# A change to a kernel

A Trainium2 kernel in Tile. Each change is traced through the code before it is run; then its result is given, and at the end why.

## The inputs

From the reference program:

~~~python
D_MODEL = 2048
BATCH = 1
SEQ = 256
DEPTH = 1
HEAD_DIM = 128
N_HEADS_SB = (D_MODEL // HEAD_DIM) // 2
N_HEADS_DSA = (D_MODEL // HEAD_DIM) - N_HEADS_SB
SB_WIDTH = N_HEADS_SB * HEAD_DIM
DSA_WIDTH = N_HEADS_DSA * HEAD_DIM
IDX_HEADS = 16
IDX_DIM = 64
TOPK_MAX = 256
ROPE_THETA = 500000.0
ROPE_FRACTION = 4
D_FF = 5504
CONV_WIDTH = 3
Q_BLOCK = 128
EPS = 1e-6
NEG_BIG = -1e30
COL_SIZES = (
    SB_WIDTH, SB_WIDTH, SB_WIDTH,
    DSA_WIDTH, HEAD_DIM, HEAD_DIM,
    IDX_HEADS * IDX_DIM, IDX_DIM,
    IDX_HEADS,
)
IN_COLS = sum(COL_SIZES)
SPLIT_POINTS = tuple(int(v) for v in np.cumsum(COL_SIZES)[:-1])
kernel_name = "hybrid_sb_dsa_convffn_adaln"
_first_inputs = setup_inputs
_narrow_inputs = setup_inputs
~~~

The reference program's inputs, by name, type and shape:

~~~text
x: float32 [1, 256, 2048]
c: float32 [1, 2048]
positions: int32 [1, 256]
w_ada: float32 [1, 2048, 12288]
b_ada: float32 [1, 12288]
norm1_g: float32 [1, 2048]
w_in: float32 [1, 2048, 5456]
sb_norm_g: float32 [1, 1024]
dsa_norm_g: float32 [1, 1024]
w_out: float32 [1, 2048, 2048]
norm2_g: float32 [1, 2048]
w_up: float32 [1, 2048, 11008]
conv_w: float32 [1, 3, 11008]
conv_b: float32 [1, 11008]
w_down: float32 [1, 5504, 2048]
final_norm_g: float32 [2048]
~~~

## The kernel

This version passes the check below. Parts that the changes do not touch are left out, as marked.

~~~python
import math
from contextlib import ExitStack
import numpy as np
import concourse.bass as bass
import concourse.tile as tile
from concourse import mybir
from concourse._compat import with_exitstack
F32 = mybir.dt.float32
F32R = mybir.dt.float32r
BF16 = mybir.dt.bfloat16
I32 = mybir.dt.int32
AF = mybir.ActivationFunctionType
ALU = mybir.AluOpType
AX = mybir.AxisListType
PSUM = bass.MemoryType.PSUM
P = 128
D = 2048
S = 256
NT = 2
KT = 16
HD = 128
NH = 8
IH = 16
ID = 64
FF = 5504
FT = 43
EPS = 1e-6
NEG = -1e30
QS = HD ** -0.5
IS = (IH ** -0.5) * (ID ** -0.5)
THETA = 500000.0
A2W = 336
PB, PN1, PN2, PSG, PDG, PCW, PCB, PC, PGF = 0, 96, 112, 128, 136, 144, 402, 488, 504
PW = 520
R = {"B0": (1.0,), "V0": (1.0,), "qk0": (1.0,), "A1": (0.8,), "B1": (0.5, 0), "V1": (0.5, 0.5), "qk1": (0.2, 1.8),
     "O0": (0.8,), "O1": (0.8,), "U0": (2.0,), "U": (0.7,), "late": 12}
@with_exitstack
def layer(ctx: ExitStack, tc: tile.TileContext, a, out):
    nc = tc.nc
    V, A, T, DMA = nc.vector, nc.scalar, nc.tensor, nc.sync
    cp = ctx.enter_context(tc.tile_pool(name="cp", bufs=1))
    wp = ctx.enter_context(tc.tile_pool(name="wp", bufs=1))
    def b8(shape, dt, name):
        return wp.tile(shape, dt, name=name, tag="b8", bufs=17)
    def s2(shape, dt, name):
        return wp.tile(shape, dt, name=name, tag="s2", bufs=3)
    def sm(n, name):
        return wp.tile([P, n], F32, name=name, tag="sm", bufs=8)
    psum_pool = [None]
    def ps(name, dt=F32, tag="ps"):
        pool, bufs = psum_pool[0]
        return pool.tile([P, 512], dt, name=name, tag=tag, bufs=bufs[tag])
    par = cp.tile([P, PW], F32, name="par")
    DMA.dma_start(out=par, in_=a["par"])
    ident = cp.tile([P, P], F32, name="ident")
    DMA.dma_start(out=ident, in_=a["ident"])
    posi = cp.tile([P, NT], I32, name="posi")
    DMA.dma_start(out=posi, in_=a["pos"])
    xT = [b8([P, 8, S], F32, f"xT{i}") for i in range(2)]
    for i in range(4):
        DMA.dma_start(out=xT[i // 2][:, (i % 2) * 4:(i % 2) * 4 + 4, :], in_=a["xT"][:, 4 * i:4 * i + 4, :])
    cst = cp.tile([P, P + 24], F32, name="cst")
# ... lines 63 to 67 left out
    sbm = cp.tile([P, 384], BF16, name="sbm")
    V.tensor_copy(out=sbm, in_=mk)
    mk = s2([P, S], F32, "mk1")
    DMA.dma_start(out=mk, in_=a["cm"])
    cm = cp.tile([P, S], BF16, name="cm")
    V.tensor_copy(out=cm, in_=mk)
    identb = cp.tile([P, P], BF16, name="identb")
    V.tensor_copy(out=identb, in_=ident)
    nones = cp.tile([P, P], F32, name="nones")
    V.memset(nones, -1.0)
    epsc = cp.tile([P, 1], F32, name="epsc")
    V.memset(epsc, EPS)
    mod = cp.tile([P, 96], F32, name="mod")
    amul = cp.tile([P, 32], F32, name="amul")
    def rb(name):
        return wp.tile([P, S], F32, name=name, tag="rb", bufs=2)
    def rms_b(nss, width, y, name):
        l = s2([P, S], F32, name + "l")
        A.activation(l, nss, AF.Ln, scale=-1.0 / width, bias=epsc)
        v = s2([P, S], F32, name + "v")
        V.tensor_scalar(out=v, in0=nss, scalar1=-1.0 / width, scalar2=EPS, op0=ALU.mult, op1=ALU.add)
        A.activation(y, l, AF.Exp, scale=-0.5)
        V.scalar_tensor_tensor(out=l, in0=y, scalar=-0.5, in1=y, op0=ALU.mult, op1=ALU.mult)
        V.tensor_tensor(out=l, in0=l, in1=v, op=ALU.mult)
        V.scalar_tensor_tensor(out=y, in0=l, scalar=1.5, in1=y, op0=ALU.add, op1=ALU.mult)
    def load(src, n, name):
        w = wp.tile([P, 2048], F32, name=name, tag="raw", bufs=4)
        DMA.dma_start(out=w[:, 0:n], in_=src)
        return w
    def split(w, off, n, name):
        wh = wp.tile([P, 1024], F32R, name=name + "h", tag="wh", bufs=3)
        wl = wp.tile([P, 1024], F32R, name=name + "l", tag="wl", bufs=3)
        A.copy(out=wh[:, 0:n], in_=w[:, off:off + n])
        V.tensor_tensor(out=wl[:, 0:n], in0=w[:, off:off + n], in1=wh[:, 0:n].bitcast(F32), op=ALU.subtract)
        return wh, wl
    def nat(pt, xh, xl, wh, wl, first, last):
        T.matmul(pt, lhsT=xh, rhs=wh, start=first, stop=False)
        T.matmul(pt, lhsT=xh, rhs=wl, start=False, stop=False)
        T.matmul(pt, lhsT=xl, rhs=wh, start=False, stop=last)
    def trn(pt, xh, xl, wh, wl, first, last):
        T.matmul(pt, lhsT=wh, rhs=xh, start=first, stop=False)
        T.matmul(pt, lhsT=wh, rhs=xl, start=False, stop=False)
        T.matmul(pt, lhsT=wl, rhs=xh, start=False, stop=last)
    ctx1 = ExitStack()
    pool1 = ctx1.enter_context(tc.tile_pool(name="psA", bufs=8, space=PSUM))
    psum_pool[0] = (pool1, {"ps": 8})
    csil = cp.tile([P, KT], F32, name="csil")
    A.activation(csil, par[:, PC:PC + KT], AF.Silu)
    scb = b8([P, D], F32, "scb")
    for g in range(4):
        pt = ps(f"cb{g}")
        for j in range(4):
            k = 4 * g + j
            T.transpose(pt[:, j * P:(j + 1) * P], csil[:, k:k + 1].to_broadcast([P, P]), ident)
        A.copy(out=scb[:, g * 512:(g + 1) * 512], in_=pt)
    def ada_pe(j0, q, st={}):
        if q == 0:
            st[j0] = ps(f"ap{j0}", tag=ptag[0])
        pt = st[j0]
        w = load(a["wg"][(j0 - 32) // 4, q], 2048, f"wg{j0}{q}")
        for j in range(4):
            k = 4 * q + j
            T.matmul(pt[32 * j:32 * j + 32, :], lhsT=csil[:, k:k + 1].to_broadcast([P, 32]),
                     rhs=w[:, j * 512:(j + 1) * 512], start=q == 0, stop=q == 3)
        if q < 3:
            return
        rw = s2([P, 512], F32, f"rw{j0}")
        A.copy(out=rw, in_=pt)
        pt = ps(f"aq{j0}", tag=ptag[0])
        for j in range(4):
            T.transpose(pt[:, j * P:(j + 1) * P], rw[:, j * P:(j + 1) * P], ident)
        V.tensor_reduce(out=mod[:, j0:j0 + 4], in_=pt.rearrange("p (n r c) -> p n r c", n=4, r=4)[:, :, :, 0],
                        axis=AX.X, op=ALU.add)
    ptag = ["ps"]
    def ada(j):
        w = load(a["wa"][j], 2048, f"wa{j}")
        V.scalar_tensor_tensor(out=w, in0=w, scalar=1.0, in1=scb, op0=ALU.mult, op1=ALU.mult,
                               accum_out=mod[:, j:j + 1])
    ws = b8([P, D], F32, "ws")
    sq1 = [b8([P, 8, S], F32, f"sq1{i}") for i in range(2)]
    for i in range(4):
        sl = (i // 2, slice((i % 2) * 4, (i % 2) * 4 + 4))
        A.activation(sq1[sl[0]][:, sl[1], :], xT[sl[0]][:, sl[1], :], AF.Square)
    for i in range(1, 4):
        V.tensor_tensor(out=sq1[0][:, 0:4, :], in0=sq1[0][:, 0:4, :],
                        in1=sq1[i // 2][:, (i % 2) * 4:(i % 2) * 4 + 4, :], op=ALU.add)
    V.tensor_tensor(out=sq1[0][:, 0:2, :], in0=sq1[0][:, 0:2, :], in1=sq1[0][:, 2:4, :], op=ALU.add)
    pt = ps("ss1")
    for i in range(2):
        T.matmul(pt[:, 0:S], lhsT=nones, rhs=sq1[0][:, i, :], start=i == 0, stop=i == 1)
    r1 = ws[:, 1792:2048]
    rms_b(pt[:, 0:S], D, r1, "r1")
    b2 = cp.tile([P, KT], F32, name="b2")
    V.tensor_scalar(out=b2, in0=par[:, PB + 64:PB + 80], scalar1=1.0, scalar2=None, op0=ALU.add)
    b1 = cp.tile([P, KT], F32, name="b1")
    V.tensor_scalar(out=b1, in0=par[:, PB + 16:PB + 32], scalar1=1.0, scalar2=None, op0=ALU.add)
    posf = cp.tile([P, NT], F32, name="posf")
    V.tensor_copy(out=posf, in_=posi)
    ang = sm(48, "ang")
    for t in range(NT):
        V.tensor_scalar(out=ang[:, t * 24:(t + 1) * 24], in0=invf, scalar1=posf[:, t:t + 1], scalar2=None, op0=ALU.mult)
    MAGIC = 1.5 * 2.0 ** 23
    kk = sm(48, "kk")
    V.tensor_scalar(out=kk, in0=ang, scalar1=1.0 / (2 * math.pi), scalar2=MAGIC, op0=ALU.mult, op1=ALU.add)
    V.tensor_scalar(out=kk, in0=kk, scalar1=MAGIC, scalar2=None, op0=ALU.subtract)
    kh = sm(48, "kh")
    V.tensor_scalar(out=kh, in0=kk, scalar1=1.0 / 2048, scalar2=MAGIC, op0=ALU.mult, op1=ALU.add)
    V.tensor_scalar(out=kh, in0=kh, scalar1=MAGIC, scalar2=2048.0, op0=ALU.subtract, op1=ALU.mult)
    kl = sm(48, "kl")
    V.tensor_tensor(out=kl, in0=kk, in1=kh, op=ALU.subtract)
# ... lines 178 to 181 left out
        p_ = math.floor(rem * 2.0 ** bits) / 2.0 ** bits
        parts.append(p_)
        rem -= p_
    for p_ in parts:
# ... lines 186 to 188 left out
    V.tensor_scalar(out=sang, in0=ang, scalar1=-math.pi + 1e-6, scalar2=math.pi - 1e-6, op0=ALU.max, op1=ALU.min)
# ... lines 190 to 192 left out
    V.tensor_scalar(out=cang, in0=ang, scalar1=-1.0, scalar2=None, op0=ALU.mult)
    V.tensor_tensor(out=cang, in0=cang, in1=ang, op=ALU.max)
    V.tensor_scalar(out=cang, in0=cang, scalar1=-1.0, scalar2=math.pi / 2, op0=ALU.mult, op1=ALU.add)
# ... lines 196 to 198 left out
    tc.add_manual_dep(pre.ins, last_sin.ins.name,
# ... lines 200 to 209 left out
    def rope(x, t, H, rd, o, name):
        h = rd // 2
        u = s2([P, H, rd], F32, name + "u")
        v = s2([P, H, rd], F32, name + "v")
        c = rc[:, t:t + 1, o:o + rd].to_broadcast([P, H, rd])
        V.tensor_tensor(out=u, in0=x, in1=c, op=ALU.mult)
        s0 = rs[:, t:t + 1, o:o + h].to_broadcast([P, H, h])
        s1 = rs[:, t:t + 1, o + h:o + rd].to_broadcast([P, H, h])
        V.tensor_tensor(out=v[:, :, 0:h], in0=x[:, :, h:rd], in1=s0, op=ALU.mult)
        V.tensor_tensor(out=v[:, :, h:rd], in0=x[:, :, 0:h], in1=s1, op=ALU.mult)
        V.tensor_tensor(out=x, in0=u, in1=v, op=ALU.add)
    def modulate(dh, dl, x, am, rb, sh, name):
        h = s2([P, S], F32, name)
        V.scalar_tensor_tensor(out=h, in0=x, scalar=am, in1=rb, op0=ALU.mult, op1=ALU.mult)
        A.activation(dh, h, AF.Identity, bias=sh)
        V.scalar_tensor_tensor(out=dl, in0=h, scalar=sh, in1=dh.bitcast(F32), op0=ALU.add, op1=ALU.subtract)
    hh = [None, None]
    hl = [None, None]
    def h_alloc(i):
        hh[i] = b8([P, 8, S], F32R, f"hh{i}")
        hl[i] = b8([P, 8, S], F32R, f"hl{i}")
    def h_make(k):
        i, j = k // 8, k % 8
        V.scalar_tensor_tensor(out=amul[:, k:k + 1], in0=mod[:, 16 + k:17 + k], scalar=b1[:, k:k + 1],
                               in1=par[:, PN1 + k:PN1 + k + 1], op0=ALU.add, op1=ALU.mult)
        sh = mod[:, k:k + 1]
        V.tensor_tensor(out=sh, in0=sh, in1=par[:, PB + k:PB + k + 1], op=ALU.add)
        modulate(hh[i][:, j, :], hl[i][:, j, :], xT[i][:, j, :], amul[:, k:k + 1], r1, sh, f"h{k}")
    qix = b8([P, NT, 1024], F32, "qix")
    qds = b8([P, NT, 1024], F32, "qds")
    a2 = ws[:, 0:NT * A2W].rearrange("p (t n) -> p t n", t=NT)
    kixT, kdsT, sqs = (ws[:, 768 + i * S:768 + (i + 1) * S] for i in range(3))
    vsb = b8([P, NT, 1024], F32, "vsb")
    qk = [b8([P, 8, S], F32, f"qk{i}") for i in range(2)]
    def put(half, dst, src, scale=1.0):
        if half == 0:
            if scale == 1.0:
                A.copy(out=dst, in_=src)
            else:
                A.mul(out=dst, in_=src, mul=scale)
        elif scale == 1.0:
            V.tensor_tensor(out=dst, in0=src, in1=dst, op=ALU.add)
        else:
            V.scalar_tensor_tensor(out=dst, in0=src, scalar=scale, in1=dst, op0=ALU.mult, op1=ALU.add)
    pending = []
    pend_pe = []
    credit = [0.0, 0.0]
    def pump(*rates):
        for i, l in enumerate((pending, pend_pe)[:len(rates)]):
            credit[i] += rates[i]
            while credit[i] >= 1.0 and l:
                credit[i] -= 1.0
                l.pop(0)()
    def flush(*ls):
        for l in ls:
            while l:
                l.pop(0)()
        credit[:] = 0.0, 0.0
    def do_A(half):
        acc = [[ps(f"A{half}{g}{t}") for t in range(NT)] for g in range(4)]
        for j in range(8):
            k = half * 8 + j
            if half == 0:
                ada(16 + k)
                ada(k)
            w = load(a["wA"][k], 2048, f"wA{k}")
            h_make(k)
            if half == 1:
                pump(*R["A1"])
            for p_ in range(2):
                wh, wl = split(w, p_ * 1024, 1024, f"wA{k}{p_}")
                for c in range(2):
                    for t in range(NT):
                        nat(acc[2 * p_ + c][t], hh[half][:, j, t * P:(t + 1) * P], hl[half][:, j, t * P:(t + 1) * P],
                            wh[:, c * 512:(c + 1) * 512], wl[:, c * 512:(c + 1) * 512], j == 0, j == 7)
        for g in range(4):
            for t in range(NT):
                if g < 2:
                    put(half, qix[:, t, g * 512:(g + 1) * 512], acc[g][t])
                else:
                    put(half, qds[:, t, (g - 2) * 512:(g - 1) * 512], acc[g][t], QS)
    def do_A2(half):
        acc = [ps(f"B{half}{t}", tag=ptag[0]) for t in range(NT)]
        for q in range(2):
            w = load(a["wA2"][half * 2 + q], 4 * A2W, f"wA2{half}{q}")
            pump(*R["B%d" % half])
            for p_ in range(2):
                wh, wl = split(w, p_ * 2 * A2W, 2 * A2W, f"wA2{half}{q}{p_}")
                for jj in range(2):
                    j = q * 4 + p_ * 2 + jj
                    for t in range(NT):
                        nat(acc[t][:, 0:A2W], hh[half][:, j, t * P:(t + 1) * P], hl[half][:, j, t * P:(t + 1) * P],
                            wh[:, jj * A2W:(jj + 1) * A2W], wl[:, jj * A2W:(jj + 1) * A2W], j == 0, j == 7)
        for t in range(NT):
            put(half, a2[:, t, :], acc[t][:, 0:A2W])
    def do_V(half, g):
        acc = [ps(f"V{half}{g}{t}", tag=ptag[0]) for t in range(NT)]
        for q in range(2):
            pump(*R["V%d" % half])
            w = load(a["wV"][g, half * 2 + q], 2048, f"wV{half}{g}{q}")
            for p_ in range(2):
                wh, wl = split(w, p_ * 1024, 1024, f"wV{half}{g}{q}{p_}")
                for jj in range(2):
                    j = q * 4 + p_ * 2 + jj
                    for t in range(NT):
                        nat(acc[t], hh[half][:, j, t * P:(t + 1) * P], hl[half][:, j, t * P:(t + 1) * P],
                            wh[:, jj * 512:(jj + 1) * 512], wl[:, jj * 512:(jj + 1) * 512], j == 0, j == 7)
        for t in range(NT):
            put(half, vsb[:, t, g * 512:(g + 1) * 512], acc[t])
    def do_QK(half, h):
        w = load(a["wQK"][half, h], 2048, f"wQK{half}{h}")
        acc = ps(f"QK{half}{h}", tag=ptag[0])
        for p_ in range(2):
            wh, wl = split(w, p_ * 1024, 1024, f"wQK{half}{h}{p_}")
            for j in range(8):
                trn(acc[:, p_ * S:(p_ + 1) * S], hh[half][:, j, :], hl[half][:, j, :],
                    wh[:, j * P:(j + 1) * P], wl[:, j * P:(j + 1) * P], j == 0, j == 7)
        dst = qk[h // 4]
        put(half, dst[:, (h % 4) * 2, :], acc[:, 0:S], QS)
        put(half, dst[:, (h % 4) * 2 + 1, :], acc[:, S:2 * S])
    h_alloc(0)
    do_A(0)
    for k in range(8, 16):
        pending.append(lambda k=k: ada(16 + k))
        pending.append(lambda k=k: ada(k))
    do_A2(0)
    for g in range(2):
        do_V(0, g)
    for h in range(NH):
        do_QK(0, h)
        pump(*R["qk0"])
    flush(pending)
    for j in range(32, 48, 4):
        for q in range(4):
            pend_pe.append(lambda j=j, q=q: ada_pe(j, q))
            for k in ((j - 32) + q, ):
                pending.append(lambda k=k: ada(64 + k))
                pending.append(lambda k=k: ada(48 + k))
    h_alloc(1)
    do_A(1)
    do_A2(1)
    ctx1.close()
    ctx2 = ExitStack()
    pool2 = ctx2.enter_context(tc.tile_pool(name="psB", bufs=4, space=PSUM))
    psum_pool[0] = (pool2, {"acc": 4, "att": 4})
    ptag[0] = "acc"
    for t in range(NT):
        rope(a2[:, t, 0:ID].rearrange("p (h d) -> p h d", h=1)[:, :, 0:16], t, 1, 16, 32, f"ki{t}")
        rope(qix[:, t, :].rearrange("p (h d) -> p h d", d=ID)[:, :, 0:16], t, IH, 16, 32, f"qi{t}")
    kd = s2([P, NT, P], F32, "kd")
    pt = ps("kixp", tag="att")
    for t in range(NT):
        V.tensor_copy(out=kd[:, t, 0:ID], in_=a2[:, t, 0:ID])
        V.tensor_copy(out=kd[:, t, ID:P], in_=a2[:, t, 0:ID])
        T.transpose(pt[:, t * P:(t + 1) * P], kd[:, t, :], ident)
    A.copy(out=kixT, in_=pt[:, 0:S])
    wix = cp.tile([P, NT, IH], F32, name="wix")
    V.tensor_scalar(out=wix, in0=a2[:, :, ID:ID + IH], scalar1=IS, scalar2=None, op0=ALU.mult)
# ... lines 368 to 370 left out
            pt = ps(f"qixp{t}{g}", tag="att")
# ... lines 372 to 375 left out
    def sc_t(L, name):
        sc_n[0] += 1
        return scw[:, sc_n[0] - 1, 0:L]
    mb = [None, None]
    for t in range(NT):
        L = P * (t + 1)
# ... lines 382 to 386 left out
                pt = ps(f"rel{t}{g}{par_}", tag="att")
# ... lines 388 to 407 left out
        V.tensor_tensor(out=sacc[0], in0=sacc[0], in1=sacc[1], op=ALU.add)
# ... lines 409 to 415 left out
        V.tensor_scalar(out=mb[t], in0=cur, scalar1=-2e38, scalar2=NEG, op0=ALU.is_gt, op1=ALU.mult)
        V.tensor_tensor(out=mb[t], in0=mb[t], in1=cmt, op=ALU.add)
# ... lines 418 to 420 left out
    pt = ps("kdsp", tag="att")
    for t in range(NT):
        T.transpose(pt[:, t * P:(t + 1) * P], a2[:, t, 80:80 + HD], ident)
    A.copy(out=kdsT, in_=pt[:, 0:S])
    qdsT = b8([P, 8, S], F32, "qdsT")
    for t in range(NT):
        for g in range(2):
            pt = ps(f"qdsp{t}{g}", tag="att")
            for j in range(4):
                T.transpose(pt[:, j * P:(j + 1) * P], qds[:, t, (4 * g + j) * P:(4 * g + j + 1) * P], ident)
            A.copy(out=qdsT[:, 4 * g:4 * g + 4, t * P:(t + 1) * P], in_=pt.rearrange("p (k t) -> p k t", k=4))
    od = b8([P, NH, S], F32, "od")
    pss = ps("pss", tag="att")
    for t in range(NT):
        L = P * (t + 1)
        npb = 512 // L
        pr = b8([P, NH, L], F32, f"p{t}")
        pT = b8([P, t + 1, NH, P], F32, f"pT{t}")
        for g in range(NH // npb):
            pt = ps(f"lg{t}{g}", tag="att")
            pv = pt.rearrange("p (n l) -> p n l", n=npb)
# ... lines 442 to 459 left out
                pt = ps(f"pp{t}{s_}{g}", tag="att")
# ... lines 461 to 463 left out
        for g in range(2):
            pt = ps(f"av{t}{g}", tag="att")
            pv = pt.rearrange("p (k t) -> p k t", k=4)
            for s_ in range(t + 1):
                T.matmul(pv, lhsT=a2[:, s_, 80 + HD:80 + 2 * HD], rhs=pT[:, s_, 4 * g:4 * g + 4, :],
                         start=s_ == 0, stop=s_ == t)
            A.copy(out=od[:, 4 * g:4 * g + 4, t * P:(t + 1) * P], in_=pv)
    dsq = b8([P, NH, S], F32, "dsq")
    A.activation(dsq, od, AF.Square)
    for w_ in (4, 2):
        V.tensor_tensor(out=dsq[:, 0:w_, :], in0=dsq[:, 0:w_, :], in1=dsq[:, w_:2 * w_, :], op=ALU.add)
    for i in range(2):
        T.matmul(pss[:, 0:S], lhsT=nones, rhs=dsq[:, i, :], start=i == 0, stop=i == 1)
    rdb = rb("rds")
    rms_b(pss[:, 0:S], NH * HD, rdb, "rds")
    odh = b8([P, NH, S], F32R, "odh")
    odl = b8([P, NH, S], F32R, "odl")
    def norm_o(o, rb, pg, oh, ol, name):
        for h in range(NH):
            og = s2([P, S], F32, f"{name}{h}")
            V.scalar_tensor_tensor(out=og, in0=o[:, h, :], scalar=par[:, pg + h:pg + h + 1], in1=rb,
                                   op0=ALU.mult, op1=ALU.mult)
            A.copy(out=oh[:, h, :], in_=og)
            V.tensor_tensor(out=ol[:, h, :], in0=og, in1=oh[:, h, :].bitcast(F32), op=ALU.subtract)
    norm_o(od, rdb, PDG, odh, odl, "ogd")
    os_ = b8([P, NH, S], F32, "os")
    def sb_head(h):
        q = qk[h // 4][:, (h % 4) * 2, :]
        k = qk[h // 4][:, (h % 4) * 2 + 1, :]
        pt = ps(f"z{h}", tag="att")
        z = pt[:, 0:384]
        T.matmul(z, lhsT=identb, rhs=sbm, start=True, stop=False)
        T.matmul(z[:, 0:S], lhsT=k[:, 0:P], rhs=q, start=False, stop=False)
        T.matmul(z[:, S:384], lhsT=k[:, P:S], rhs=q[:, P:S], start=False, stop=True)
        zs = s2([P, 384], F32, f"zs{h}")
        A.copy(out=zs, in_=z)
        e = s2([P, 384], F32, f"e{h}")
        A.activation(e, z, AF.Abs)
        A.activation(e, e, AF.Exp, scale=-1.0)
        A.activation(e, e, AF.Ln, bias=1.0)
        V.scalar_tensor_tensor(out=e, in0=z, scalar=0.0, in1=e, op0=ALU.max, op1=ALU.add)
        pt = ps(f"u{h}", tag="att")
        T.matmul(pt[:, 0:384], lhsT=negu, rhs=e, start=True, stop=False)
        T.matmul(pt[:, P:S], lhsT=nones, rhs=e[:, S:384], start=False, stop=True)
        w = zs
        V.tensor_tensor(out=w, in0=pt[:, 0:384], in1=zs, op=ALU.add)
        A.activation(w, w, AF.Exp)
        po = ps(f"o{h}", tag="att")
        T.matmul(po[:, 0:S], lhsT=vsb[:, 0, h * P:(h + 1) * P], rhs=w[:, 0:S], start=True, stop=False)
        T.matmul(po[:, P:S], lhsT=vsb[:, 1, h * P:(h + 1) * P], rhs=w[:, S:384], start=False, stop=True)
        A.copy(out=os_[:, h, :], in_=po[:, 0:S])
        if h == 0:
            A.activation(sqs, po[:, 0:S], AF.Square)
        else:
            sq = s2([P, S], F32, f"sq{h}")
            A.activation(sq, po[:, 0:S], AF.Square)
            V.tensor_tensor(out=sqs, in0=sqs, in1=sq, op=ALU.add)
    for g in range(2):
        do_V(1, g)
    for h in range(NH):
        do_QK(1, h)
        pump(*R["qk1"])
        sb_head(h)
    flush(pend_pe)
    V.tensor_tensor(out=mod[:, 32:48], in0=mod[:, 32:48], in1=par[:, PB + 32:PB + 48], op=ALU.add)
    def do_O(acc, m, s, xh, xl):
        w = load(a["wO"][m, s], 2048, f"wO{m}{s}")
        for p_ in range(2):
            wh, wl = split(w, p_ * 1024, 1024, f"wO{m}{s}{p_}")
            for j in range(8):
                trn(acc[:, p_ * S:(p_ + 1) * S], xh[:, j, :], xl[:, j, :], wh[:, j * P:(j + 1) * P],
                    wl[:, j * P:(j + 1) * P], s == 0 and p_ == 0 and j == 0, s == 1 and p_ == 1 and j == 7)
    acc = [ps(f"O{m}", tag="acc") for m in range(4)]
    for m in range(4):
        do_O(acc[m], m, 0, odh, odl)
        pump(*R["O0"])
    pt = ps("pssb", tag="att")
    T.matmul(pt[:, 0:S], lhsT=nones, rhs=sqs, start=True, stop=True)
    rsb = rb("rsb")
    rms_b(pt[:, 0:S], NH * HD, rsb, "rsb")
    osh = b8([P, NH, S], F32R, "osh")
    osl = b8([P, NH, S], F32R, "osl")
    norm_o(os_, rsb, PSG, osh, osl, "ogs")
    x1T = [b8([P, 8, S], F32, f"x1T{i}") for i in range(2)]
    sq2 = ws[:, 1536:1792]
    def resid(dst, acc, gate, res, sqsum, k, name):
        V.scalar_tensor_tensor(out=dst, in0=acc, scalar=gate, in1=res, op0=ALU.mult, op1=ALU.add)
        if k == 0:
            A.activation(sqsum, dst, AF.Square)
            return None
        sq = s2([P, S], F32, f"{name}{k}")
        A.activation(sq, dst, AF.Square)
        if k == KT - 1:
            return sq
        V.tensor_tensor(out=sqsum, in0=sqsum, in1=sq, op=ALU.add)
    for m in range(8):
        if m >= 4:
            acc.append(ps(f"O{m}", tag="acc"))
            do_O(acc[m], m, 0, odh, odl)
            pump(*R["O1"])
        do_O(acc[m], m, 1, osh, osl)
        pump(*R["O1"])
        for p_ in range(2):
            k = 2 * m + p_
            last = resid(x1T[k // 8][:, k % 8, :], acc[m][:, p_ * S:(p_ + 1) * S], mod[:, 32 + k:33 + k],
                         xT[k // 8][:, k % 8, :], sq2, k, "x1q")
    while len(pending) > R['late']:
        pending.pop(0)()
    pt = ps("pss2", tag="att")
    T.matmul(pt[:, 0:S], lhsT=nones, rhs=sq2, start=True, stop=False)
    T.matmul(pt[:, 0:S], lhsT=nones, rhs=last, start=False, stop=True)
    r2 = rb("r2")
    rms_b(pt[:, 0:S], D, r2, "r2")
    h2h = [b8([P, 8, S], F32R, f"h2h{i}") for i in range(2)]
    h2l = [b8([P, 8, S], F32R, f"h2l{i}") for i in range(2)]
    def h2_make(k):
        i, j = k // 8, k % 8
        sh, am = mod[:, 48 + k:49 + k], amul[:, 16 + k:17 + k]
        V.tensor_tensor(out=sh, in0=sh, in1=par[:, PB + 48 + k:PB + 49 + k], op=ALU.add)
        V.scalar_tensor_tensor(out=am, in0=mod[:, 64 + k:65 + k], scalar=b2[:, k:k + 1],
                               in1=par[:, PN2 + k:PN2 + k + 1], op0=ALU.add, op1=ALU.mult)
        modulate(h2h[i][:, j, :], h2l[i][:, j, :], x1T[i][:, j, :], am, r2, sh, f"h2{k}")
    for k in range(8):
        h2_make(k)
    ctx2.close()
    ctx3 = ExitStack()
    pool3 = ctx3.enter_context(tc.tile_pool(name="psC", bufs=8, space=PSUM))
    psum_pool[0] = (pool3, {"ps": 8})
    ptag[0] = "ps"
    aT = []
    G0 = 8
    uacc = {}
    def do_U(f, i):
        if i == 0:
            uacc[f] = ps(f"U{f}")
        w = load(a["wU"][f, i], 2048, f"wU{f}{i}")
        for gv in range(2):
            wh, wl = split(w, gv * 1024, 1024, f"wU{f}{i}{gv}")
            for j in range(8):
                trn(uacc[f][:, gv * S:(gv + 1) * S], h2h[i][:, j, :], h2l[i][:, j, :], wh[:, j * P:(j + 1) * P],
                    wl[:, j * P:(j + 1) * P], i == 0 and gv == 0 and j == 0, i == 1 and gv == 1 and j == 7)
    for f in range(G0):
        do_U(f, 0)
        pump(*R["U0"])
    flush(pending)
    for j in range(80, 96):
        pending.append(lambda j=j: ada(j))
    for k in range(8, 16):
        h2_make(k)
    for f in range(FT):
        if f >= G0:
            do_U(f, 0)
        do_U(f, 1)
        acc = uacc.pop(f)
        pump(*R["U"])
        uc = s2([P, 2, S], F32, f"uc{f}")
        for gv in range(2):
            i = 2 * f + gv
            u = acc[:, gv * S:(gv + 1) * S]
            A.activation(uc[:, gv, :], u, AF.Identity, scale=par[:, PCW + 3 * i + 2:PCW + 3 * i + 3],
                         bias=par[:, PCB + i:PCB + i + 1])
            for sft in (1, 2):
# ... lines 626 to 629 left out
        if f % 4 == 0:
            aT.append(b8([P, 4, 2, S], F32R, f"aT{f}"))
        at = aT[f // 4][:, f % 4, :, :]
        V.tensor_tensor(out=uc[:, 1, :], in0=uc[:, 0, :], in1=uc[:, 1, :], op=ALU.mult)
        A.copy(out=at[:, 0, :], in_=uc[:, 1, :])
        V.tensor_tensor(out=at[:, 1, :], in0=uc[:, 1, :], in1=at[:, 0, :].bitcast(F32), op=ALU.subtract)
    V.tensor_tensor(out=mod[:, 80:96], in0=mod[:, 80:96], in1=par[:, PB + 80:PB + 96], op=ALU.add)
    sq3 = rb("sq3")
    for q in range(FT):
        w = load(a["wD"][:, q * 2048:(q + 1) * 2048], 2048, f"wD{q}")
        for p_ in range(2):
            wh, wl = split(w, p_ * 1024, 1024, f"wD{q}{p_}")
            for j in range(8):
                k, f = divmod((2 * q + p_) * 8 + j, FT)
                if f == 0:
                    acc = ps(f"W{k}")
                trn(acc[:, 0:S], aT[f // 4][:, f % 4, 0, :], aT[f // 4][:, f % 4, 1, :], wh[:, j * P:(j + 1) * P],
                    wl[:, j * P:(j + 1) * P], f == 0, f == FT - 1)
                if f == FT - 1:
                    xk = x1T[k // 8][:, k % 8, :]
                    last = resid(xk, acc[:, 0:S], mod[:, 80 + k:81 + k], xk, sq3, k, "x2q")
                    A.activation(xk, xk, AF.Copy, scale=par[:, PGF + k:PGF + k + 1])
    pt = ps("pss3")
    T.matmul(pt[:, 0:S], lhsT=nones, rhs=sq3, start=True, stop=False)
    T.matmul(pt[:, 0:S], lhsT=nones, rhs=last, start=False, stop=True)
    r3 = rb("r3")
    rms_b(pt[:, 0:S], D, r3, "r3")
    for i in range(4):
        y = x1T[i // 2][:, (i % 2) * 4:(i % 2) * 4 + 4, :]
        V.tensor_tensor(out=y, in0=y, in1=r3.rearrange("p (n t) -> p n t", n=1).to_broadcast([P, 4, S]), op=ALU.mult)
        DMA.dma_start(out=out[:, 4 * i:4 * i + 4, :], in_=y)
    ctx3.close()
def _layout(inputs):
    c = np.ascontiguousarray
    f = lambda n: np.asarray(inputs[n])
    col = lambda v: v.reshape(-1, P).T
    w_ada, w_in, w_out = f("w_ada")[0], f("w_in")[0], f("w_out")[0]
    w_up, w_down = f("w_up")[0], f("w_down")[0]
    arr = {}
    arr["wa"] = c(w_ada.reshape(D, 96, P).transpose(1, 2, 0))
    wg = w_ada[:, 4096:6144].reshape(4, 4, P, 4, 512)
    arr["wg"] = c(wg.transpose(3, 0, 2, 1, 4)).reshape(4, 4, P, 2048)
    arr["wA"] = c(np.concatenate([w_in[:, 4352:5376], w_in[:, 3072:4096]], axis=1).reshape(KT, P, 2048))
    wa2 = np.concatenate([w_in[:, 5376:5456], w_in[:, 4096:4352]], axis=1)
    arr["wA2"] = c(wa2.reshape(4, 4, P, A2W).transpose(0, 2, 1, 3)).reshape(4, P, 4 * A2W)
    wv = w_in[:, 2048:3072].reshape(4, 4, P, 2, 512)
    arr["wV"] = c(wv.transpose(3, 0, 2, 1, 4)).reshape(2, 4, P, 2048)
    wqk = np.stack([w_in[:, 0:1024], w_in[:, 1024:2048]]).reshape(2, 2, 8, P, NH, P)
    arr["wQK"] = c(wqk.transpose(1, 4, 3, 0, 2, 5)).reshape(2, NH, P, 2048)
    wo = np.concatenate([w_out[1024:], w_out[:1024]], axis=0).reshape(2, 8, P, 8, 2, P)
    arr["wO"] = c(wo.transpose(3, 0, 2, 4, 1, 5)).reshape(8, 2, P, 2048)
    wu = w_up.reshape(2, 8, P, 2, FT, P)
    arr["wU"] = c(wu.transpose(4, 0, 2, 3, 1, 5)).reshape(FT, 2, P, 2048)
    wd = w_down.reshape(FT, P, KT, P)
    arr["wD"] = c(wd.transpose(1, 2, 0, 3)).reshape(P, KT * FT * P)
    cw = f("conv_w")[0].reshape(3, 2, FT, P).transpose(3, 2, 1, 0).reshape(P, 6 * FT)
    cb = f("conv_b")[0].reshape(2, FT, P).transpose(2, 1, 0).reshape(P, 2 * FT)
# ... lines 687 to 696 left out
    fr = np.tile(np.concatenate(fr)[None], (P, 1))
# ... lines 698 to 704 left out
def kernel(**inputs):
    import concourse.bacc as _bacc
    from concourse.bass_utils import run_bass_kernel_spmd as _run
    nc = _bacc.Bacc("TRN2", target_bir_lowering=False, num_devices=1)
    arr = _layout(inputs)
    aps = {n: nc.dram_tensor(n, v.shape, mybir.dt.from_np(v.dtype), kind="ExternalInput").ap()
           for n, v in arr.items()}
    out = nc.dram_tensor("out", (P, KT, S), F32, kind="ExternalOutput").ap()
    with tile.TileContext(nc) as tc:
        layer(tc, aps, out)
    r = _run(nc, [arr], core_ids=[0])
    return np.ascontiguousarray(r.results[0]["out"].transpose(2, 1, 0)).reshape(1, S, D)
~~~

## The check

Each version is built for the chip and then run in the instruction-level simulator with its race detector on. The run must end, and the outputs must be finite and agree with the reference within bounds. A version can fail by a data race, a semaphore race, a deadlock, NaN or inf, wrong values, a read of memory that it has not written, or a refusal by the build. The simulator fills memory that was never written with NaN and refuses most reads of bytes that still belong to an earlier tile. Tile gives a tile its slot at its first write; tiles of one tag take their slots in the order in which the code first writes them, while other ready work may be reordered; a deadlock over slots is found when the kernel is built.

## Change 1, to the kernel above

~~~diff
--- before.py
+++ after.py
@@ -32,8 +32,11 @@
 A2W = 336
 PB, PN1, PN2, PSG, PDG, PCW, PCB, PC, PGF = 0, 96, 112, 128, 136, 144, 402, 488, 504
 PW = 520
-R = {"B0": (1.0,), "V0": (1.0,), "qk0": (1.0,), "A1": (0.8,), "B1": (0.5, 0), "V1": (0.5, 0.5), "qk1": (0.2, 1.8),
-     "O0": (0.8,), "O1": (0.8,), "U0": (2.0,), "U": (0.7,), "late": 12}
+R = {"A": ((0, 0), (0.7, 0), (0.7, 0)), "B": ((0, 2.0), (0, 2.0), (1, 0)), "V": ((0, 1.1), (0, 1.1), (0.5, 0.5)),
+     "qk": ((0, 1.4), (0, 1.4), (0.1, 1.7)), "O": ((0.9, 0.8), (0.8, 0.8)), "U": ((1.3, 1.7), (0.3, 0.7)), "gap": (0, 4),
+     "late": (15, 0), "peO": (40, 5)}
+PEG = [24, 8, 28, 12, 36, 40, 44, 48]
+PARTS = [4, 6, 6]
 @with_exitstack
 def layer(ctx: ExitStack, tc: tile.TileContext, a, out):
     nc = tc.nc
@@ -81,15 +84,26 @@
     amul = cp.tile([P, 32], F32, name="amul")
     def rb(name):
         return wp.tile([P, S], F32, name=name, tag="rb", bufs=2)
-    def rms_b(nss, width, y, name):
-        l = s2([P, S], F32, name + "l")
+    def rms_b(sqs_, width, y, name, tag):
+        pt = ps(name + "p", tag=tag)
+        for t in range(NT):
+            for i, sq in enumerate(sqs_):
+                T.matmul(pt[:, t:t + 1], lhsT=sq[:, t * P:(t + 1) * P], rhs=nones[:, 0:1], start=i == 0,
+                         stop=i == len(sqs_) - 1)
+        nss = pt[:, 0:NT]
+        l = sm(NT, name + "l")
         A.activation(l, nss, AF.Ln, scale=-1.0 / width, bias=epsc)
-        v = s2([P, S], F32, name + "v")
+        v = sm(NT, name + "v")
         V.tensor_scalar(out=v, in0=nss, scalar1=-1.0 / width, scalar2=EPS, op0=ALU.mult, op1=ALU.add)
-        A.activation(y, l, AF.Exp, scale=-0.5)
-        V.scalar_tensor_tensor(out=l, in0=y, scalar=-0.5, in1=y, op0=ALU.mult, op1=ALU.mult)
+        r = sm(NT, name + "y")
+        A.activation(r, l, AF.Exp, scale=-0.5)
+        V.scalar_tensor_tensor(out=l, in0=r, scalar=-0.5, in1=r, op0=ALU.mult, op1=ALU.mult)
         V.tensor_tensor(out=l, in0=l, in1=v, op=ALU.mult)
-        V.scalar_tensor_tensor(out=y, in0=l, scalar=1.5, in1=y, op0=ALU.add, op1=ALU.mult)
+        V.scalar_tensor_tensor(out=r, in0=l, scalar=1.5, in1=r, op0=ALU.add, op1=ALU.mult)
+        pt = ps(name + "b", tag=tag)
+        for t in range(NT):
+            T.transpose(pt[:, t * P:(t + 1) * P], r[:, t:t + 1].to_broadcast([P, P]), ident)
+        A.copy(out=y, in_=pt[:, 0:S])
     def load(src, n, name):
         w = wp.tile([P, 2048], F32, name=name, tag="raw", bufs=4)
         DMA.dma_start(out=w[:, 0:n], in_=src)
@@ -124,7 +138,7 @@
         if q == 0:
             st[j0] = ps(f"ap{j0}", tag=ptag[0])
         pt = st[j0]
-        w = load(a["wg"][(j0 - 32) // 4, q], 2048, f"wg{j0}{q}")
+        w = load(a["wg"][PEG.index(j0), q], 2048, f"wg{j0}{q}")
         for j in range(4):
             k = 4 * q + j
             T.matmul(pt[32 * j:32 * j + 32, :], lhsT=csil[:, k:k + 1].to_broadcast([P, 32]),
@@ -152,11 +166,8 @@
         V.tensor_tensor(out=sq1[0][:, 0:4, :], in0=sq1[0][:, 0:4, :],
                         in1=sq1[i // 2][:, (i % 2) * 4:(i % 2) * 4 + 4, :], op=ALU.add)
     V.tensor_tensor(out=sq1[0][:, 0:2, :], in0=sq1[0][:, 0:2, :], in1=sq1[0][:, 2:4, :], op=ALU.add)
-    pt = ps("ss1")
-    for i in range(2):
-        T.matmul(pt[:, 0:S], lhsT=nones, rhs=sq1[0][:, i, :], start=i == 0, stop=i == 1)
     r1 = ws[:, 1792:2048]
-    rms_b(pt[:, 0:S], D, r1, "r1")
+    rms_b([sq1[0][:, 0, :], sq1[0][:, 1, :]], D, r1, "r1", "ps")
     b2 = cp.tile([P, KT], F32, name="b2")
     V.tensor_scalar(out=b2, in0=par[:, PB + 64:PB + 80], scalar1=1.0, scalar2=None, op0=ALU.add)
     b1 = cp.tile([P, KT], F32, name="b1")
@@ -223,18 +234,13 @@
         V.scalar_tensor_tensor(out=h, in0=x, scalar=am, in1=rb, op0=ALU.mult, op1=ALU.mult)
         A.activation(dh, h, AF.Identity, bias=sh)
         V.scalar_tensor_tensor(out=dl, in0=h, scalar=sh, in1=dh.bitcast(F32), op0=ALU.add, op1=ALU.subtract)
-    hh = [None, None]
-    hl = [None, None]
-    def h_alloc(i):
-        hh[i] = b8([P, 8, S], F32R, f"hh{i}")
-        hl[i] = b8([P, 8, S], F32R, f"hl{i}")
-    def h_make(k):
-        i, j = k // 8, k % 8
+    hh, hl = {}, {}
+    def h_make(k, pi, j):
         V.scalar_tensor_tensor(out=amul[:, k:k + 1], in0=mod[:, 16 + k:17 + k], scalar=b1[:, k:k + 1],
                                in1=par[:, PN1 + k:PN1 + k + 1], op0=ALU.add, op1=ALU.mult)
         sh = mod[:, k:k + 1]
         V.tensor_tensor(out=sh, in0=sh, in1=par[:, PB + k:PB + k + 1], op=ALU.add)
-        modulate(hh[i][:, j, :], hl[i][:, j, :], xT[i][:, j, :], amul[:, k:k + 1], r1, sh, f"h{k}")
+        modulate(hh[pi][:, j, :], hl[pi][:, j, :], xT[k // 8][:, k % 8, :], amul[:, k:k + 1], r1, sh, f"h{k}")
     qix = b8([P, NT, 1024], F32, "qix")
     qds = b8([P, NT, 1024], F32, "qds")
     a2 = ws[:, 0:NT * A2W].rearrange("p (t n) -> p t n", t=NT)
@@ -251,103 +257,110 @@
             V.tensor_tensor(out=dst, in0=src, in1=dst, op=ALU.add)
         else:
             V.scalar_tensor_tensor(out=dst, in0=src, scalar=scale, in1=dst, op0=ALU.mult, op1=ALU.add)
-    pending = []
-    pend_pe = []
+    pending, pend_pe = [], []
     credit = [0.0, 0.0]
+    emitted = set()
+    def queue(groups):
+        for j0 in groups:
+            if j0 in PEG:
+                pend_pe.extend([(j0, lambda q=q, j0=j0: ada_pe(j0, q)) for q in range(4)])
+            else:
+                pending.extend([(j, lambda j=j: ada(j)) for j in range(j0, j0 + 4)])
+    def emit(l):
+        j, f = l.pop(0)
+        f()
+        if l is pending:
+            emitted.add(j)
+        elif not l or l[0][0] != j:
+            emitted.update(range(j, j + 4))
     def pump(*rates):
-        for i, l in enumerate((pending, pend_pe)[:len(rates)]):
+        for i, l in enumerate((pending, pend_pe)):
             credit[i] += rates[i]
             while credit[i] >= 1.0 and l:
                 credit[i] -= 1.0
-                l.pop(0)()
-    def flush(*ls):
-        for l in ls:
-            while l:
-                l.pop(0)()
-        credit[:] = 0.0, 0.0
-    def do_A(half):
-        acc = [[ps(f"A{half}{g}{t}") for t in range(NT)] for g in range(4)]
-        for j in range(8):
-            k = half * 8 + j
-            if half == 0:
-                ada(16 + k)
-                ada(k)
+                emit(l)
+    def need(j):
+        l = pend_pe if j // 4 * 4 in PEG else pending
+        while j not in emitted:
+            emit(l)
+    def need_pe(js):
+        for j in js:
+            if j // 4 * 4 in PEG:
+                need(j)
+    P0 = [sum(PARTS[:i]) for i in range(len(PARTS))]
+    def do_A(pi):
+        need_pe([16 + P0[pi] + j for j in range(PARTS[pi])] + [P0[pi] + j for j in range(PARTS[pi])])
+        hh[pi] = b8([P, PARTS[pi], S], F32R, f"hh{pi}")
+        hl[pi] = b8([P, PARTS[pi], S], F32R, f"hl{pi}")
+        acc = [[ps(f"A{pi}{g}{t}") for t in range(NT)] for g in range(4)]
+        for j in range(PARTS[pi]):
+            k = P0[pi] + j
+            need(16 + k)
+            need(k)
             w = load(a["wA"][k], 2048, f"wA{k}")
-            h_make(k)
-            if half == 1:
-                pump(*R["A1"])
+            h_make(k, pi, j)
+            pump(*R["A"][pi])
             for p_ in range(2):
                 wh, wl = split(w, p_ * 1024, 1024, f"wA{k}{p_}")
                 for c in range(2):
                     for t in range(NT):
-                        nat(acc[2 * p_ + c][t], hh[half][:, j, t * P:(t + 1) * P], hl[half][:, j, t * P:(t + 1) * P],
-                            wh[:, c * 512:(c + 1) * 512], wl[:, c * 512:(c + 1) * 512], j == 0, j == 7)
+                        nat(acc[2 * p_ + c][t], hh[pi][:, j, t * P:(t + 1) * P], hl[pi][:, j, t * P:(t + 1) * P],
+                            wh[:, c * 512:(c + 1) * 512], wl[:, c * 512:(c + 1) * 512], j == 0, j == PARTS[pi] - 1)
         for g in range(4):
             for t in range(NT):
                 if g < 2:
-                    put(half, qix[:, t, g * 512:(g + 1) * 512], acc[g][t])
+                    put(pi, qix[:, t, g * 512:(g + 1) * 512], acc[g][t])
                 else:
-                    put(half, qds[:, t, (g - 2) * 512:(g - 1) * 512], acc[g][t], QS)
-    def do_A2(half):
-        acc = [ps(f"B{half}{t}", tag=ptag[0]) for t in range(NT)]
-        for q in range(2):
-            w = load(a["wA2"][half * 2 + q], 4 * A2W, f"wA2{half}{q}")
-            pump(*R["B%d" % half])
-            for p_ in range(2):
-                wh, wl = split(w, p_ * 2 * A2W, 2 * A2W, f"wA2{half}{q}{p_}")
-                for jj in range(2):
-                    j = q * 4 + p_ * 2 + jj
+                    put(pi, qds[:, t, (g - 2) * 512:(g - 1) * 512], acc[g][t], QS)
+    def natural(pi, src, width, per_load, acc, rate, name):
+        n = PARTS[pi]
+        for k0 in range(0, n, per_load):
+            nk = min(per_load, n - k0)
+            w = load(src[:, k0 * width:(k0 + nk) * width], nk * width, f"{name}w{k0}")
+            pump(*rate)
+            for k1 in range(0, nk, 2):
+                n2 = min(2, nk - k1)
+                wh, wl = split(w, k1 * width, n2 * width, f"{name}{k0}{k1}")
+                for jj in range(n2):
+                    j = k0 + k1 + jj
                     for t in range(NT):
-                        nat(acc[t][:, 0:A2W], hh[half][:, j, t * P:(t + 1) * P], hl[half][:, j, t * P:(t + 1) * P],
-                            wh[:, jj * A2W:(jj + 1) * A2W], wl[:, jj * A2W:(jj + 1) * A2W], j == 0, j == 7)
+                        nat(acc[t][:, 0:width], hh[pi][:, j, t * P:(t + 1) * P], hl[pi][:, j, t * P:(t + 1) * P],
+                            wh[:, jj * width:(jj + 1) * width], wl[:, jj * width:(jj + 1) * width], j == 0, j == n - 1)
+    def do_A2(pi):
+        acc = [ps(f"B{pi}{t}", tag=ptag[0]) for t in range(NT)]
+        natural(pi, a[f"wA2_{pi}"], A2W, 6, acc, R["B"][pi], f"B{pi}")
         for t in range(NT):
-            put(half, a2[:, t, :], acc[t][:, 0:A2W])
-    def do_V(half, g):
-        acc = [ps(f"V{half}{g}{t}", tag=ptag[0]) for t in range(NT)]
-        for q in range(2):
-            pump(*R["V%d" % half])
-            w = load(a["wV"][g, half * 2 + q], 2048, f"wV{half}{g}{q}")
-            for p_ in range(2):
-                wh, wl = split(w, p_ * 1024, 1024, f"wV{half}{g}{q}{p_}")
-                for jj in range(2):
-                    j = q * 4 + p_ * 2 + jj
-                    for t in range(NT):
-                        nat(acc[t], hh[half][:, j, t * P:(t + 1) * P], hl[half][:, j, t * P:(t + 1) * P],
-                            wh[:, jj * 512:(jj + 1) * 512], wl[:, jj * 512:(jj + 1) * 512], j == 0, j == 7)
+            put(pi, a2[:, t, :], acc[t][:, 0:A2W])
+    def do_V(pi, g):
+        acc = [ps(f"V{pi}{g}{t}", tag=ptag[0]) for t in range(NT)]
+        natural(pi, a[f"wV_{pi}"][g], 512, 4, acc, R["V"][pi], f"V{pi}{g}")
         for t in range(NT):
-            put(half, vsb[:, t, g * 512:(g + 1) * 512], acc[t])
-    def do_QK(half, h):
-        w = load(a["wQK"][half, h], 2048, f"wQK{half}{h}")
-        acc = ps(f"QK{half}{h}", tag=ptag[0])
+            put(pi, vsb[:, t, g * 512:(g + 1) * 512], acc[t])
+    def do_QK(pi, h):
+        n = PARTS[pi]
+        w = load(a[f"wQK_{pi}"][h], 2 * n * P, f"wQK{pi}{h}")
+        acc = ps(f"QK{pi}{h}", tag=ptag[0])
         for p_ in range(2):
-            wh, wl = split(w, p_ * 1024, 1024, f"wQK{half}{h}{p_}")
-            for j in range(8):
-                trn(acc[:, p_ * S:(p_ + 1) * S], hh[half][:, j, :], hl[half][:, j, :],
-                    wh[:, j * P:(j + 1) * P], wl[:, j * P:(j + 1) * P], j == 0, j == 7)
+            wh, wl = split(w, p_ * n * P, n * P, f"wQK{pi}{h}{p_}")
+            for j in range(n):
+                trn(acc[:, p_ * S:(p_ + 1) * S], hh[pi][:, j, :], hl[pi][:, j, :],
+                    wh[:, j * P:(j + 1) * P], wl[:, j * P:(j + 1) * P], j == 0, j == n - 1)
         dst = qk[h // 4]
-        put(half, dst[:, (h % 4) * 2, :], acc[:, 0:S], QS)
-        put(half, dst[:, (h % 4) * 2 + 1, :], acc[:, S:2 * S])
-    h_alloc(0)
-    do_A(0)
-    for k in range(8, 16):
-        pending.append(lambda k=k: ada(16 + k))
-        pending.append(lambda k=k: ada(k))
-    do_A2(0)
-    for g in range(2):
-        do_V(0, g)
-    for h in range(NH):
-        do_QK(0, h)
-        pump(*R["qk0"])
-    flush(pending)
-    for j in range(32, 48, 4):
-        for q in range(4):
-            pend_pe.append(lambda j=j, q=q: ada_pe(j, q))
-            for k in ((j - 32) + q, ):
-                pending.append(lambda k=k: ada(64 + k))
-                pending.append(lambda k=k: ada(48 + k))
-    h_alloc(1)
-    do_A(1)
-    do_A2(1)
+        put(pi, dst[:, (h % 4) * 2, :], acc[:, 0:S], QS)
+        put(pi, dst[:, (h % 4) * 2 + 1, :], acc[:, S:2 * S])
+    queue((16, 0, 20, 4, 24, 8, 28, 12, 32, 36, 40, 44, 64, 48, 68, 52, 72, 56, 76, 60))
+    pending.sort(key=lambda e: (e[0] >= 32, e[0] % 16 if e[0] < 32 else 0))
+    last_p = len(PARTS) - 1
+    for pi in range(last_p):
+        do_A(pi)
+        do_A2(pi)
+        for g in range(2):
+            do_V(pi, g)
+        for h in range(NH):
+            do_QK(pi, h)
+            pump(*R["qk"][pi])
+    do_A(last_p)
+    do_A2(last_p)
     ctx1.close()
     ctx2 = ExitStack()
     pool2 = ctx2.enter_context(tc.tile_pool(name="psB", bufs=4, space=PSUM))
@@ -430,7 +443,6 @@
                 T.transpose(pt[:, j * P:(j + 1) * P], qds[:, t, (4 * g + j) * P:(4 * g + j + 1) * P], ident)
             A.copy(out=qdsT[:, 4 * g:4 * g + 4, t * P:(t + 1) * P], in_=pt.rearrange("p (k t) -> p k t", k=4))
     od = b8([P, NH, S], F32, "od")
-    pss = ps("pss", tag="att")
     for t in range(NT):
         L = P * (t + 1)
         npb = 512 // L
@@ -472,10 +484,8 @@
     A.activation(dsq, od, AF.Square)
     for w_ in (4, 2):
         V.tensor_tensor(out=dsq[:, 0:w_, :], in0=dsq[:, 0:w_, :], in1=dsq[:, w_:2 * w_, :], op=ALU.add)
-    for i in range(2):
-        T.matmul(pss[:, 0:S], lhsT=nones, rhs=dsq[:, i, :], start=i == 0, stop=i == 1)
     rdb = rb("rds")
-    rms_b(pss[:, 0:S], NH * HD, rdb, "rds")
+    rms_b([dsq[:, 0, :], dsq[:, 1, :]], NH * HD, rdb, "rds", "att")
     odh = b8([P, NH, S], F32R, "odh")
     odl = b8([P, NH, S], F32R, "odl")
     def norm_o(o, rb, pg, oh, ol, name):
@@ -519,12 +529,16 @@
             A.activation(sq, po[:, 0:S], AF.Square)
             V.tensor_tensor(out=sqs, in0=sqs, in1=sq, op=ALU.add)
     for g in range(2):
-        do_V(1, g)
+        do_V(last_p, g)
     for h in range(NH):
-        do_QK(1, h)
-        pump(*R["qk1"])
+        do_QK(last_p, h)
+        pump(*R["qk"][last_p])
         sb_head(h)
-    flush(pend_pe)
+    for i, l in enumerate((pending, pend_pe)):
+        while len(l) > R["peO"][i]:
+            emit(l)
+    for j in range(32, 48):
+        need(j)
     V.tensor_tensor(out=mod[:, 32:48], in0=mod[:, 32:48], in1=par[:, PB + 32:PB + 48], op=ALU.add)
     def do_O(acc, m, s, xh, xl):
         w = load(a["wO"][m, s], 2048, f"wO{m}{s}")
@@ -536,11 +550,9 @@
     acc = [ps(f"O{m}", tag="acc") for m in range(4)]
     for m in range(4):
         do_O(acc[m], m, 0, odh, odl)
-        pump(*R["O0"])
-    pt = ps("pssb", tag="att")
-    T.matmul(pt[:, 0:S], lhsT=nones, rhs=sqs, start=True, stop=True)
+        pump(*R["O"][0])
     rsb = rb("rsb")
-    rms_b(pt[:, 0:S], NH * HD, rsb, "rsb")
+    rms_b([sqs], NH * HD, rsb, "rsb", "att")
     osh = b8([P, NH, S], F32R, "osh")
     osl = b8([P, NH, S], F32R, "osl")
     norm_o(os_, rsb, PSG, osh, osl, "ogs")
@@ -560,23 +572,25 @@
         if m >= 4:
             acc.append(ps(f"O{m}", tag="acc"))
             do_O(acc[m], m, 0, odh, odl)
-            pump(*R["O1"])
+            pump(*R["O"][1])
         do_O(acc[m], m, 1, osh, osl)
-        pump(*R["O1"])
+        pump(*R["O"][1])
         for p_ in range(2):
             k = 2 * m + p_
             last = resid(x1T[k // 8][:, k % 8, :], acc[m][:, p_ * S:(p_ + 1) * S], mod[:, 32 + k:33 + k],
                          xT[k // 8][:, k % 8, :], sq2, k, "x1q")
-    while len(pending) > R['late']:
-        pending.pop(0)()
-    pt = ps("pss2", tag="att")
-    T.matmul(pt[:, 0:S], lhsT=nones, rhs=sq2, start=True, stop=False)
-    T.matmul(pt[:, 0:S], lhsT=nones, rhs=last, start=False, stop=True)
+    for i, l in enumerate((pending, pend_pe)):
+        while len(l) > R["late"][i]:
+            emit(l)
+    queue((80, 84, 88, 92))
+    pump(*R["gap"])
     r2 = rb("r2")
-    rms_b(pt[:, 0:S], D, r2, "r2")
+    rms_b([sq2, last], D, r2, "r2", "att")
     h2h = [b8([P, 8, S], F32R, f"h2h{i}") for i in range(2)]
     h2l = [b8([P, 8, S], F32R, f"h2l{i}") for i in range(2)]
     def h2_make(k):
+        need(48 + k)
+        need(64 + k)
         i, j = k // 8, k % 8
         sh, am = mod[:, 48 + k:49 + k], amul[:, 16 + k:17 + k]
         V.tensor_tensor(out=sh, in0=sh, in1=par[:, PB + 48 + k:PB + 49 + k], op=ALU.add)
@@ -604,10 +618,7 @@
                     wl[:, j * P:(j + 1) * P], i == 0 and gv == 0 and j == 0, i == 1 and gv == 1 and j == 7)
     for f in range(G0):
         do_U(f, 0)
-        pump(*R["U0"])
-    flush(pending)
-    for j in range(80, 96):
-        pending.append(lambda j=j: ada(j))
+        pump(*R["U"][0])
     for k in range(8, 16):
         h2_make(k)
     for f in range(FT):
@@ -615,7 +626,7 @@
             do_U(f, 0)
         do_U(f, 1)
         acc = uacc.pop(f)
-        pump(*R["U"])
+        pump(*R["U"][1])
         uc = s2([P, 2, S], F32, f"uc{f}")
         for gv in range(2):
             i = 2 * f + gv
@@ -633,6 +644,8 @@
         V.tensor_tensor(out=uc[:, 1, :], in0=uc[:, 0, :], in1=uc[:, 1, :], op=ALU.mult)
         A.copy(out=at[:, 0, :], in_=uc[:, 1, :])
         V.tensor_tensor(out=at[:, 1, :], in0=uc[:, 1, :], in1=at[:, 0, :].bitcast(F32), op=ALU.subtract)
+    for j in range(80, 96):
+        need(j)
     V.tensor_tensor(out=mod[:, 80:96], in0=mod[:, 80:96], in1=par[:, PB + 80:PB + 96], op=ALU.add)
     sq3 = rb("sq3")
     for q in range(FT):
@@ -649,11 +662,8 @@
                     xk = x1T[k // 8][:, k % 8, :]
                     last = resid(xk, acc[:, 0:S], mod[:, 80 + k:81 + k], xk, sq3, k, "x2q")
                     A.activation(xk, xk, AF.Copy, scale=par[:, PGF + k:PGF + k + 1])
-    pt = ps("pss3")
-    T.matmul(pt[:, 0:S], lhsT=nones, rhs=sq3, start=True, stop=False)
-    T.matmul(pt[:, 0:S], lhsT=nones, rhs=last, start=False, stop=True)
     r3 = rb("r3")
-    rms_b(pt[:, 0:S], D, r3, "r3")
+    rms_b([sq3, last], D, r3, "r3", "ps")
     for i in range(4):
         y = x1T[i // 2][:, (i % 2) * 4:(i % 2) * 4 + 4, :]
         V.tensor_tensor(out=y, in0=y, in1=r3.rearrange("p (n t) -> p n t", n=1).to_broadcast([P, 4, S]), op=ALU.mult)
@@ -667,15 +677,17 @@
     w_up, w_down = f("w_up")[0], f("w_down")[0]
     arr = {}
     arr["wa"] = c(w_ada.reshape(D, 96, P).transpose(1, 2, 0))
-    wg = w_ada[:, 4096:6144].reshape(4, 4, P, 4, 512)
-    arr["wg"] = c(wg.transpose(3, 0, 2, 1, 4)).reshape(4, 4, P, 2048)
+    wg = np.stack([w_ada[:, j * P:(j + 4) * P] for j in PEG]).reshape(len(PEG), 4, 4, P, 512)
+    arr["wg"] = c(wg.transpose(0, 1, 3, 2, 4)).reshape(len(PEG), 4, P, 2048)
     arr["wA"] = c(np.concatenate([w_in[:, 4352:5376], w_in[:, 3072:4096]], axis=1).reshape(KT, P, 2048))
     wa2 = np.concatenate([w_in[:, 5376:5456], w_in[:, 4096:4352]], axis=1)
-    arr["wA2"] = c(wa2.reshape(4, 4, P, A2W).transpose(0, 2, 1, 3)).reshape(4, P, 4 * A2W)
-    wv = w_in[:, 2048:3072].reshape(4, 4, P, 2, 512)
-    arr["wV"] = c(wv.transpose(3, 0, 2, 1, 4)).reshape(2, 4, P, 2048)
-    wqk = np.stack([w_in[:, 0:1024], w_in[:, 1024:2048]]).reshape(2, 2, 8, P, NH, P)
-    arr["wQK"] = c(wqk.transpose(1, 4, 3, 0, 2, 5)).reshape(2, NH, P, 2048)
+    wv = w_in[:, 2048:3072].reshape(KT, P, 2, 512)
+    wqk = np.stack([w_in[:, 0:1024], w_in[:, 1024:2048]]).reshape(2, KT, P, NH, P)
+    for i, n in enumerate(PARTS):
+        ks = slice(sum(PARTS[:i]), sum(PARTS[:i + 1]))
+        arr[f"wA2_{i}"] = c(wa2.reshape(KT, P, A2W)[ks].transpose(1, 0, 2)).reshape(P, n * A2W)
+        arr[f"wV_{i}"] = c(wv[ks].transpose(2, 1, 0, 3)).reshape(2, P, n * 512)
+        arr[f"wQK_{i}"] = c(wqk[:, ks].transpose(3, 2, 0, 1, 4)).reshape(NH, P, 2 * n * P)
     wo = np.concatenate([w_out[1024:], w_out[:1024]], axis=0).reshape(2, 8, P, 8, 2, P)
     arr["wO"] = c(wo.transpose(3, 0, 2, 4, 1, 5)).reshape(8, 2, P, 2048)
     wu = w_up.reshape(2, 8, P, 2, FT, P)
~~~

### Trace

1. The diff, hunk by hunk.
 - `R`, `PEG`, `PARTS = [4, 6, 6]`: new rates, eight column groups computed on TensorE, three row parts instead of two halves.
 - `rms_b`: takes the squares and makes its own two PSUM tiles ("p", "b"). Its small values sit in tag "sm" (8 slots), and a broadcast transpose fills `y`.
 - `ada_pe`: `wg` index through `PEG.index(j0)`. The r1 sum moves into `rms_b`.
 - `h_make`: part index `pi`, with `hh`/`hl` as dicts.
 - `queue`/`emit`/`pump`/`need`/`need_pe`: the deferred-work lists. `do_A`, `natural`, `do_A2`, `do_V`, `do_QK` work per part, on tags "ps", "raw", "wh", "wl".
 - The part loop, then `last_p` in the second phase; `pss` removed; list draining by "peO" and "late"; the last group queued before r2; `need` in `h2_make` and before the `mod` adds.
 - `_layout`: `wg` by PEG, and `wA2_i`, `wV_i`, `wQK_i` by part.

2. `rms_b`: does `lhsT=sq[:, t*P:(t+1)*P]` with `rhs=nones[:, 0:1]` give the right value? The contraction runs over the 128 feature lanes, so column `t` receives minus the sum of squares for token `t*128+p`. The scale `-1.0/width` restores the sign. Columns 0 and 1 share a bank, and the second column's start clears written-bits. The Trainium skill's PSUM page says that clears bits and not data, and column 0's group is finished by then, so its value stays. The broadcast transpose then puts r of token j in column j on every partition, the form `y` had. Three "sm" tiles per call fit 8 slots. Closed.

3. Layouts. `wA2_i`: row p, then k, then 336 columns; `natural` slices `k0*width`. Six chunks make 2016 elements (at most 2048), and a pair makes 672 (at most 1024). `wV_i[g]`: 4*512 = 2048 per load, and for six chunks the second load is 1024. `wQK_i[h]` is q then k, each n*128, at most 768 per split. `wg`: the stack reshapes to (group, q, j, p, 512), and the transpose to (group, q, p, j, 512) matches `w[:, j*512:...]`. Indices agree.

4. The lists. Groups in `PEG` go to `pend_pe` in queue order: 24, 8, 28, 12, 36, 40, 44, 48, with four entries each, 32 in all. The other groups go to `pending`; after the sort they run 16, 0, 17, 1, ..., 23, 7, then the rest. `emit` marks a TensorE group done when the next entry has another `j`. Does `need(16+k); need(k)` for k = 0..3 find its columns? It pops 16, 0, ..., 19, 3 from `pending`, and `need_pe` finds none of these in `PEG`. Part 0's `do_A` is served.

5. What does a half-emitted TensorE group hold? `st[j0] = ps(f"ap{j0}", tag=ptag[0])` is written at q = 0 and read by `A.copy(out=rw, in_=pt)` only after q = 3. Between them it holds one of the 8 "ps" slots. `do_A` makes 4*2 = 8 accumulators of that same tag, all live from j = 0 until the `put` after the last j. Is every group complete whenever `do_A` begins?

6. Count the entries emitted in part 0. `do_A(0)` pumps (0, 0): none. `do_A2(0)`: n = 4, per_load 6, one load and one pump of 2.0, so 24 q0 and q1. `do_V(0,0)`: one load, 1.1, so 24 q2, credit 0.1. `do_V(0,1)`: 1.2, so 24 q3, credit 0.2. Eight `do_QK` pumps of 1.4 bring 11.2, total 11.4, so 11 more with credit about 0.4; rounding cannot move that across an integer. The sum is 15: groups 24, 8 and 28 complete, and group 12 with q0, q1, q2 emitted and q3 not.

7. Does something finish group 12 before `do_A(1)` takes its banks? `need_pe` is called for 20..25 and 4..9. Of those 24, 25, 8, 9 are in PEG groups, already in `emitted`. It emits nothing. Inside the loop `need` asks for the same columns, and `pump(*R["A"][1])` is (0.7, 0): with credit 0.4 plus 0 no entry of `pend_pe` runs. Group 12's q3 is first written by the code in `do_A2(1)`, after `w = load(...)`. So `ap12` holds one slot and the eight accumulators need eight out of seven.

8. Which write waits? The first writes at k = 4 go `acc[0][0]`, ..., `acc[3][0]`, `acc[3][1]`; the last, at p_ = 1, c = 1, t = 1, has no slot. The other seven are released only by `put` after k = 9.

9. Could q3 be moved ahead, since it is not a first write? It needs a "raw" slot for `wg12` q3, and "raw" tiles are first written in code order. The blocked matmul keeps the `wh`/`wl` of k = 4, p_ = 1. Even if later matmuls overtake it, those on `acc[3][1]` at k = 5 and k = 6 follow the start matmul and keep their p_ = 1 pairs. All three "wh" slots are then held, and the first split of k = 7 cannot be written.

10. Thus `wA7`, `wA8`, `wA9` stay in "raw", and `B1w0` follows them; its split also stands behind k = 7 in "wh". The four "raw" slots are full with these, as the `ada` loads between them are consumed by VectorE. The q3 load is the fifth. It needs `wA7` released, which needs a "wh" slot, which needs `acc[3][1]`, which needs `ap12` released, which needs q3: a closed cycle. With less reordering the stop comes sooner.

11. Remaining places. Before `do_A(2)` the credit for `pend_pe` gains 2.0, four pumps of 1.1 and 11.2 to reach 18.0, above the 17 entries left, so that boundary would be clean. `natural` with two loads reads columns that exist. `need(80..95)` precedes the last `mod` add, and `h2_make` needs its own columns. No nearer fault appears. A few lines of `_layout` are left out; nothing in the cycle rests on them.

12. Weighing: the arithmetic and layouts hold, while the slot cycle at `do_A(1)` depends only on fixed counts (15 entries, 8 banks, 3 "wh", 4 "raw") and not on timing. The forecast is a deadlock over slots, found when the kernel is built.

Verdict before the run: it deadlocks (chance of passing: 5 in 100).

### Result

The version deadlocked.

~~~text
DeadlockException: Deadlock detected!
Tile A131_945 (needed by I-989, InstMatmult from kernel.py::118) is waiting for a slot of tag 'ps' of pool 'psA' (bufs=8); all of that tag's slots are held by A100_938, A101_939, A110_940, A111_941, A120_942, A121_943, A130_944, ap12_880.
Tile wA70h_1098 (needed by I-1100, InstTensorCopy from kernel.py::114) is waiting for a slot of tag 'wh' of pool 'wp' (bufs=3); all of that tag's slots are held by wA41h_976, wA51h_1025, wA61h_1071.
Tile wg123_1228 (needed by I-1229, InstDMACopy from kernel.py::109) is waiting for a slot of tag 'raw' of pool 'wp' (bufs=4); all of that tag's slots are held by B1w0_1226, wA7_1090, wA8_1130, wA9_1173.
If the tiles on a line above must be live at the same time, raise bufs= for their tag or give some of them another tag.
  line 725, in kernel: with tile.TileContext(nc) as tc:
~~~

## Trying a fix

Steps 5 to 10 hold: `ap12_880` and seven part-1 accumulators fill the eight 'ps' slots, `A131_945` waits, and `wg123_1228`, the fourth quarter of group 12, stands behind 'raw' and 'wh'. A repair can finish a started group before `do_A` writes its accumulators, whatever the rates.

~~~diff
--- before.py
+++ after.py
@@ -293,4 +293,6 @@
         hh[pi] = b8([P, PARTS[pi], S], F32R, f"hh{pi}")
         hl[pi] = b8([P, PARTS[pi], S], F32R, f"hl{pi}")
+        while len(pend_pe) % 4:
+            emit(pend_pe)
         acc = [[ps(f"A{pi}{g}{t}") for t in range(NT)] for g in range(4)]
         for j in range(PARTS[pi]):
~~~

Every TensorE group has four entries, so 17 left becomes 16 before `do_A(1)`; `ap12` and `aq12` are then released before eight accumulators need eight slots. In part 1 the credit reaches about 18.0, enough for all 16, so no partial group meets `do_A(2)` or `ctx1.close()`. The `b8` count stays below 17 in the part loop. The remaining risk is a second fault in the later phases or left-out lines, which the build stop hid. Chance of passing: 87 in 100.

The patched version passed the check.

The run confirms that finishing the open group before `do_A` takes its accumulators ends the deadlock, and that no later fault fails this check; the patched version was not run on a chip. The patch cures the fault. It gives up the freedom to spread group 12's last quarter into `do_A2(1)`. With other rates, a group could still be open at `ctx1.close()` or `ctx2.close()`; the same loop would belong there.

## Why change 1 failed

A tile that several deferred calls fill keeps its slot from its first write until its last reader. Code that claims all slots of that tag at once therefore must not stand between those calls when the closing call, written later, itself needs a slot that only that code's progress frees, as the fourth quarter needs a 'raw' slot here. The rule comes from the statement on first writes and the build's message; the counts come from the code.

In the passing kernel `pend_pe` was filled just before `do_A(1)`, and neither `R["A1"]` nor `R["B1"]` advanced it, so no group was open in `psA`.

On a chip. The build stops while the instructions are being ordered, so no program exists and nothing reaches a chip.

The trace in hindsight. Steps 6 and 7 decided it, and both hold: 15 entries, and nothing finishing group 12 before `do_A(1)`. The message bears out the chain of steps 8 to 10. The recount in step 11 holds for the failing version: 0.4 + 2.0 + 4.4 + 11.2 = 18.0 against 17 entries left; in the patched version 16 are left. The arithmetic and layouts that steps 2 and 3 closed are supported by the patched version's pass. The verdict rested on no left-out line.

To carry over. When deferred work that keeps a PSUM tile open over several calls is paced by fractional credits, count the entries emitted at each point where other code claims every slot of that tag, and check that no group is left half done there, unless the calls that finish it need no slot that waits for that code.
